# A change to a kernel

A Trainium2 kernel in raw Bass. Each change is traced through the code before it is run; then its result is given, and at the end why.

## The inputs

From the reference program:

~~~python
D_MODEL = 1024
BATCH = 1
SEQ = 512
DEPTH = 1
HEAD_DIM = 64
FOX_HEADS = 8
FOX_W = FOX_HEADS * HEAD_DIM
CONV_WIDTH = 512
CONV_K = 3
NSA_HEADS = 8
NSA_KV_GROUPS = 2
NSA_W = NSA_HEADS * HEAD_DIM
NSA_KV_W = NSA_KV_GROUPS * HEAD_DIM
CMP_LEN = 32
CMP_STRIDE = 16
SEL_LEN = 64
SEL_TOP = 16
WIN = 512
Q_BLOCK = 128
D_FF = 2816
FFN_CONV_K = 3
N_BRANCH = 3
EPS = 1e-6
NEG_INF = -1e30
FORCE_BONUS = 1e4
IN_SIZES = (D_MODEL, D_MODEL, D_MODEL,
            FOX_W, FOX_W, FOX_W, FOX_HEADS,
            CONV_WIDTH, CONV_WIDTH, CONV_WIDTH,
            NSA_W,
            NSA_KV_W, NSA_KV_W,
            NSA_KV_W, NSA_KV_W,
            NSA_KV_W, NSA_KV_W,
            NSA_HEADS * 3)
IN_DIM = sum(IN_SIZES)
FOX_F_OFFSET = 3 * D_MODEL + 3 * FOX_W
kernel_name = 'hybrid_fox_shortconv_nsa_block'
~~~

The reference program's inputs, by name, type and shape:

~~~text
x: float32 [1, 512, 1024]
norm_mix_g: float32 [1, 1024]
w_in: float32 [1, 1024, 7456]
b_in: float32 [1, 7456]
cmp_pe_k: float32 [1, 32, 64]
cmp_w1_k: float32 [1, 2048, 64]
cmp_w2_k: float32 [1, 64, 64]
cmp_pe_v: float32 [1, 32, 64]
cmp_w1_v: float32 [1, 2048, 64]
cmp_w2_v: float32 [1, 64, 64]
sc_conv_w: float32 [1, 3, 512]
w_br_a: float32 [1, 512, 1024]
w_br_b: float32 [1, 512, 1024]
w_br_c: float32 [1, 512, 1024]
w_o: float32 [1, 1024, 1024]
norm_ffn_g: float32 [1, 1024]
w_up: float32 [1, 1024, 5632]
ffn_conv_w: float32 [1, 3, 2816]
w_down: float32 [1, 2816, 1024]
norm_final_g: float32 [1024]
~~~

## The kernel

This version passes the check below. Parts that the changes do not touch are left out, as marked.

~~~python
import concourse.bass as bass
from concourse import mybir
from contextlib import ExitStack
D_MODEL = 1024
SEQ = 512
HEAD_DIM = 64
FOX_HEADS = 8
NSA_HEADS = 8
BR_W = 512
D_FF = 2816
CMP_LEN = 32
CMP_STRIDE = 16
EPS = 1e-6
NEG = -8e30
SCALE = HEAD_DIM ** -0.5
P128 = 128
KT = D_MODEL // P128
QT = SEQ // P128
FT = D_FF // P128
PAIRS = FOX_HEADS // 2
CH = KT * P128
O_GA, O_GB, O_GC = 0, D_MODEL, 2 * D_MODEL
O_FQ = 3 * D_MODEL
O_FK = O_FQ + BR_W
O_FV = O_FK + BR_W
O_FF = O_FV + BR_W
O_CB = O_FF + FOX_HEADS
O_CC = O_CB + BR_W
O_CX = O_CC + BR_W
O_NQ = O_CX + BR_W
O_KC = O_NQ + BR_W
O_VC, O_KS, O_VS, O_KW, O_VW = (O_KC + P128 * n for n in range(1, 6))
O_NG = O_VW + P128
C_GATE = 0
C_FQ, C_FK = 24, 28
C_CB, C_CC, C_CX = 32, 36, 40
C_NQ = 44
C_NK = 48
C_SC = 52
C_GMIX, C_GFFN = 64, 72
C_PEK = 80
N_COLS1 = C_PEK + CMP_LEN
C_FFN = 0
C_PEV = 3 * FT
# ... lines 45 to 49 left out
N_FOX, T_FOX = 7, 7
N_CMP, T_CMP = N_FOX + 6 * PAIRS, T_FOX + 6 * PAIRS
N_NSA, T_NSA = N_CMP + 2, T_CMP + 2
N_MIX, T_MIX = N_NSA + 8 * PAIRS, T_NSA + 10 * PAIRS
N_WO, T_WO = N_MIX + 6, T_MIX + 10
N_UP, T_UP = N_WO + 8, T_WO + 8
N_DN, T_DN = N_UP + 2 * FT, T_UP + 2 * FT
N_END = N_DN + FT - 1
NSA_TILES = (0, 1, 2, 3, 5, 6, 7, 9)
Z_FOX = (1, 1)
Z_CMP = tuple(z + 3 * PAIRS for z in Z_FOX)
Z_NSA = tuple(z + 1 for z in Z_CMP)
Z_MIX = tuple(z + 5 * PAIRS for z in Z_NSA)
Z_WO = tuple(z + 5 for z in Z_MIX)
Z_UP = tuple(z + 4 for z in Z_WO)
MIX_ORDER = (("gc", 6), ("yc", 0), ("yc", 2), ("gc", 7), ("yc", 4), ("yc", 6))
BLK = 32
N_BLK = SEQ // CMP_STRIDE
CZ_W = 2 * N_BLK + 2
P_LEN = [P128 * (i + 1) for i in range(QT)]
P_OFF = [0, 128, 384, 768]
P_ALL = sum(P_LEN)
T_LEN = [SEQ - P128 * j for j in range(QT)]
T_OFF = [0, 512, 1024, 896]
def hybrid_block(nc, x, norm_mix_g, w_in, b_in, cmp_pe_k, cmp_w1_k, cmp_w2_k, cmp_pe_v, cmp_w1_v,
                 cmp_w2_v, sc_conv_w, w_br_a, w_br_b, w_br_c, w_o, norm_ffn_g, w_up, ffn_conv_w,
                 w_down, norm_final_g, out):
    F = mybir.dt.float32
    R = mybir.dt.float32r
    ACT = mybir.ActivationFunctionType
    ALU = mybir.AluOpType
    AX = mybir.AxisListType
# ... lines 82 to 85 left out
    with ExitStack() as ctx:
        def sb(name, shape, dt=F, scope=ctx):
            return scope.enter_context(nc.sbuf_tensor(name, shape, dt))
        def sem(name):
            return ctx.enter_context(nc.semaphore(name))
# ... lines 91 to 100 left out
        ident = sb("ident", [P128, P128])
# ... lines 102 to 109 left out
        with ExitStack() as s:
            x_in = sb("x_in", [P128, QT, D_MODEL], F, s)
            x_n = sb("x_n", [P128, QT, D_MODEL], F, s)
        with ExitStack() as s:
            v_f = sb("v_f", [P128, QT, BR_W], F, s)
            v2_f = sb("v2_f", [P128, QT, 2, P128], F, s)
        with ExitStack() as s:
            x2_t = sb("x2_t", [P128, QT, D_MODEL], F, s)
        br_hi = sb("br_hi", [P128, 2 * PAIRS, SEQ], R)
        with ExitStack() as s:
            x2_b = sb("x2_b", [P128, QT * D_MODEL], F, s)
        br_lo = sb("br_lo", [P128, 2 * PAIRS, SEQ], R)
        att = ExitStack()
        q_hi = sb("q_hi", [P128, SEQ], R, att)
        q_lo = sb("q_lo", [P128, SEQ], R, att)
        nk_hi = sb("nk_hi", [P128, 4, SEQ], R, att)
        nk_lo = sb("nk_lo", [P128, 4, SEQ], R, att)
        vn = sb("vn", [P128, 2, 2, QT, P128], R, att)
        with ExitStack() as s:
            rows1 = sb("rows1", [N_COLS1, P128], F, s)
# ... lines 130 to 183 left out
            g_a = sb("g_a", [P128, SEQ], F, s)
            g_b = sb("g_b", [P128, SEQ], F, s)
            alibi = sb("alibi", [P128, 2, SEQ], F, s)
            o_s = sb("o_s", [P128, SEQ], F, s)
            o_t = sb("o_t", [P128, SEQ], F, s)
        att.close()
        ffn = ExitStack()
        x2 = sb("x2", [P128, KT, SEQ], F, ffn)
        with ExitStack() as s:
            x_r = sb("x_r", [P128, QT, D_MODEL], F, s)
        act_hi = sb("act_hi", [P128, FT, SEQ], R, ffn)
        act_lo = sb("act_lo", [P128, FT, SEQ], R, ffn)
        x_sq = sb("x_sq", [P128, SEQ], F, ffn)
        x_acc = sb("x_acc", [P128, SEQ], F, ffn)
        rstd = sb("rstd", [P128, SEQ], F, ffn)
        u_t = sb("u_t", [P128, SEQ + 2], F, ffn)
        u_c = sb("u_c", [P128, SEQ], F, ffn)
        v_t = sb("v_t", [P128, SEQ], F, ffn)
        g_out = sb("g_out", [P128, D_MODEL], F, ffn)
        ffn.close()
        S = [ctx.enter_context(nc.psum_tensor(f"s_bank{n}", [P128, SEQ], F)) for n in range(5)]
        O = ctx.enter_context(nc.psum_tensor("o_bank", [P128, SEQ], F))
        Z = [ctx.enter_context(nc.psum_tensor(f"z_bank{n}", [P128, SEQ], F)) for n in range(2)]
        banks = [*S, O, *Z]
        x2_dram = nc.dram_tensor("x2_scratch", [SEQ, D_MODEL], F, kind="Internal").ap()
        cum_dram = nc.dram_tensor("cum_scratch", [FOX_HEADS, SEQ], F, kind="Internal").ap()
# ... lines 210 to 252 left out
        o_saved = sem("o_saved"); o_sum = sem("o_sum"); o_mid = sem("o_mid")
        cz_ready = sem("cz_ready"); hid_done = sem("hid_done"); hid_ready = sem("hid_ready"); sel_ready = sem("sel_ready"); hid_sum = sem("hid_sum")
        gelu_done = sem("gelu_done")
        cmp_done = sem("cmp_done"); cmp_hi = sem("cmp_hi"); cmp_lo = sem("cmp_lo")
        c_scored = sem("c_scored"); c_step = sem("c_step"); c_exp = sem("c_exp")
        c_ready = sem("c_ready"); c_t = sem("c_t"); c_t_hi = sem("c_t_hi"); c_t_lo = sem("c_t_lo")
        alibi_ready = sem("alibi_ready"); alibi_scaled = sem("alibi_scaled")
        mix_done = sem("mix_done"); gb_used = sem("gb_used")
        mix_hi = sem("mix_hi"); mix_lo = sem("mix_lo")
        xr_loaded = sem("xr_loaded"); xr_t = sem("xr_t"); xr_copied = sem("xr_copied");
        xg_hi = sem("xg_hi"); xg_lo = sem("xg_lo"); sq_done = sem("sq_done"); acc_done = sem("acc_done")
        ss_done = sem("ss_done"); rs_sqrt = sem("rs_sqrt"); rs_ready = sem("rs_ready")
        u_ready = sem("u_ready"); u_w2 = sem("u_w2"); u_step = sem("u_step"); u_silu = sem("u_silu")
        uv_done = sem("uv_done"); act_hi_done = sem("act_hi_done"); act_lo_done = sem("act_lo_done")
        down_done = sem("down_done"); x2_turned = sem("x2_turned"); x2_stored = sem("x2_stored"); x2_loaded = sem("x2_loaded")
        last_loaded = sem("last_loaded"); last_hi_done = sem("last_hi_done"); last_lo_done = sem("last_lo_done")
        y_added = sem("y_added"); y_sqd = sem("y_sqd"); y_ms = sem("y_ms"); y_sqrt = sem("y_sqrt"); y_rs = sem("y_rs")
        g_loaded = sem("g_loaded")
        y_gained = sem("y_gained"); y_low = sem("y_low"); y_high = sem("y_high"); y_stored = sem("y_stored")
# ... lines 272 to 274 left out
        N_CONST = 17
        x_bank = [S[4], O, Z[0], S[3], S[0], S[1], S[2], Z[1]]
        v2_bank = x_bank[0:QT]
        def pt_part(tile, b):
            if b < 4:
                return tile[:, b // 2, SEQ * (b % 2):SEQ * (b % 2) + SEQ], S[b][:, :]
            return tile[:, :, 2 * SEQ:P_ALL], S[4][:, :].rearrange("p (a q) -> p a q", a=2)
# ... lines 282 to 286 left out
        def _(sp):
            def view(slot, k):
                return raw[:, slot, :].rearrange("p (k m) -> p k m", k=k)
            def raw_free(n):
                if not isinstance(n, int) or n >= 2:
                    sp.wait_ge(lo_split, n - 1)
            def load8(n, slot, src, col):
                raw_free(n)
                for h in range(2):
                    sp.dma_start(view(slot, KT)[:, 4 * h:4 * h + 4, :],
                                 src[:, 4 * h:4 * h + 4, ds(col, P128)]).then_inc(raw_loaded[slot], 16)
            def load_nq(n, slot, t):
                raw_free(n)
                for g in range(2):
                    sp.dma_start(view(slot, KT)[:, :, 64 * g:64 * g + 64],
                                 w_k[:, :, ds(O_NQ + 256 * g + HEAD_DIM * t, HEAD_DIM)]).then_inc(raw_loaded[slot], 16)
            def load_ab(n, slot, m):
                raw_free(n)
                for b in range(2):
                    sp.dma_start(view(slot, KT)[:, 4 * b:4 * b + 4, :],
                                 w_br[b].rearrange("(k p) n -> p k n", p=P128)[:, :, ds(P128 * m, P128)]) \
                        .then_inc(raw_loaded[slot], 16)
# ... lines 309 to 313 left out
            for t in range(QT):
                sp.dma_start(x_in[:, t, :], x_v[:, t, :]).then_inc(x_loaded[t], 16)
            def load_v2(n, logits):
                k0, k1 = V2_K[n]
                to = raw[:, n % 2, 0:V2_W * (k1 - k0)].rearrange("p (k m) -> p k m", m=V2_W)
                if logits:
                    cols, done = ((V2_V, O_FF, FOX_HEADS), (V2_V + FOX_HEADS, O_NG, 3 * NSA_HEADS)), lg_loaded[n]
                else:
                    cols, done = ((0, O_VS, P128), (P128, O_VW, P128)), raw_loaded[n % 2]
                for c, o, m in cols:
                    sp.dma_start(to[:, :, c:c + m], w_k[:, k0:k1, o:o + m]).then_inc(done, 16)
# ... lines 325 to 335 left out
            def load_v(n):
                raw_free(n)
                for kk in range(2):
                    sp.dma_start(view(n % 2, 2)[:, kk, :], w_k[:, 2 * (n - N_V2) + kk, O_FV:O_FF]).then_inc(raw_loaded[n % 2], 16)
# ... lines 340 to 364 left out
                def load_w1(b):
                    for g in range(2):
                        for h in range(2):
                            sp.dma_start(w1[64 * g:64 * g + 64, b, ds(4 * i, 4), h, :],
                                         (cmp_w1_k, cmp_w1_v)[b][0].rearrange("(h r d) m -> h d r m", h=2, d=HEAD_DIM)[h, :, ds(4 * i, 4), :]) \
                                .then_inc(w1_loaded, 16)
# ... lines 371 to 398 left out
            def load_yc(n, m):
                raw_free(n)
                for g in range(2):
                    sp.dma_start(view(n % 2, 4)[64 * g:64 * g + 64, :, :],
                                 w_br[2].rearrange("(g t d) n -> g d t n", g=2, d=HEAD_DIM)[g, :, :, P128 * m:P128 * (m + 2)]) \
                        .then_inc(raw_loaded[n % 2], 16)
            n = N_MIX
            for step in MIX_ORDER:
                if step[0] == "yc":
                    load_yc(n, step[1])
                else:
                    load8(n, n % 2, w_k, O_GC + P128 * step[1])
                n += 1
                if step == ("yc", 2):
                    sp.wait_ge(pv_done, 2 * PAIRS + 1)
                    for t in range(QT):
                        sp.dma_start(x_r[:, t, :], x_v[:, t, :]).then_inc(xr_loaded, 16)
            for m in range(KT):
                load8(n, n % 2, wo_k, P128 * m)
                n += 1
            def load_up(i):
                load8(N_UP + 2 * i, 1, up_k, P128 * i)
                load8(N_UP + 2 * i + 1, 0, up_k, D_FF + P128 * i)
            for i in range(3):
                load_up(i)
            sp.wait_ge(x2_turned, KT)
            by_block = x2_dram.rearrange("t c -> (t c)").rearrange("(j n a i) -> a j n i", j=BLK, n=P128, a=4)
            for a in range(4):
                sp.dma_start(by_block[a], x2_b[BLK * a:BLK * a + BLK, :].rearrange("p (n i) -> p n i", i=BLK)).then_inc(x2_stored, 16)
            for i in range(3, 6):
                load_up(i)
# ... lines 430 to 434 left out
            def load_down(n, slot, j):
                raw_free(n)
                for h in range(2):
                    sp.dma_start(view(slot, 2)[:, h, :], w_down[ds(P128 * j, P128), BR_W * h:BR_W * h + BR_W]) \
                        .then_inc(raw_loaded[slot], 16)
            load_down(N_DN, 1, 0)
            load_down(N_DN + 1, 0, 1)
            sp.wait_ge(tile_done, T_DN)
            sp.dma_start(last_raw[:, :], w_down[P128 * (FT - 1):P128 * FT, :]).then_inc(last_loaded, 16)
            with sp.Fori(1, FT // 2 - 1) as i:
                load_down(N_DN + 2 * i, 1, 2 * i)
                load_down(N_DN + 2 * i + 1, 0, 2 * i + 1)
            load_down(N_END - 1, (N_END - 1) % 2, FT - 2)
            sp.dma_start(g_out[:, :], norm_final_g.rearrange("(a n) -> a n", a=1).to_broadcast([P128, D_MODEL])).then_inc(g_loaded, 16)
            out_v = out[0].rearrange("(t p) n -> p t n", p=P128)
            for t in range(QT):
# ... lines 451 to 456 left out
        def _(pool):
            def split_lo(slot, n, wide=CH):
                pool.wait_ge(hi_split, n + 1)
                pool.tensor_tensor(w_lo[:, slot, 0:wide], raw[:, slot, 0:wide], w_hi[:, slot, 0:wide].bitcast(F), ALU.subtract) \
                    .then_inc(lo_split, 1)
            pool.memset(rows1[:, HEAD_DIM:P128], 0.0).then_inc(rows_zero, 1)
            pool.memset(rows2[:, HEAD_DIM:P128], 0.0).then_inc(rows_zero, 1)
            pool.memset(ident[:, :], 0.0).then_inc(consts, 1)
            pool.memset(ones[:, :], 1.0).then_inc(consts, 1)
            pool.wait_ge(consts, 1)
# ... lines 467 to 490 left out
            def split_lo_v2(n):
                split_lo(n % 2, n, V2_W * (V2_K[n][1] - V2_K[n][0]))
# ... lines 493 to 522 left out
            pool.wait_ge(pv_done, PAIRS + 1)
            pool.wait_ge(conv_lo, PAIRS + 1)
            pool.wait_ge(cmp_done, 2)
            for a in range(2):
                pool.iota(alibi[:, a, :], [[1, SEQ]], base=P128 - SEQ, channel_multiplier=-1,
                          allow_small_or_imprecise_dtypes=True).then_inc(alibi_ready, 1)
            pool.wait_ge(alibi_ready, 2)
            pool.affine_select(out=alibi[:, :, :], in_=alibi[:, :, :], compare_op=ALU.is_ge, fill=64 * NEG,
                               base=SEQ - P128, pattern=[[0, 2], [-1, SEQ]], channel_multiplier=1).then_inc(alibi_ready, 1)
            with pool.Fori(0, (N_END - 1 - N_NSA - 2) // 2) as i:
                split_lo(1, N_NSA + 2 * i + 2)
                split_lo(0, N_NSA + 2 * i + 3)
            pool.wait_ge(last_hi_done, 1)
            pool.tensor_tensor(last_lo[:, :], last_raw[:, :], last_hi[:, :].bitcast(F), ALU.subtract).then_inc(last_lo_done, 1)
            split_lo(1, N_END - 1)
        @block.tensor
        def _(pe):
            def mm3(out, w, r, first, last):
                pe.matmul(out, w[0], r[0], start=first, stop=False)
                pe.matmul(out, w[0], r[1], start=False, stop=False)
                return pe.matmul(out, w[1], r[0], start=False, stop=last)
            def wt(slot, k, k_tiles=KT, m=0):
                wide = CH // k_tiles
                o = k * wide + m
                return w_hi[:, slot, o:o + P128], w_lo[:, slot, o:o + P128]
            def project(slot, z, n, z_count, act=(h_hi, h_lo), ready=None):
                pe.wait_ge(z_free[z], z_count)
                pe.wait_ge(lo_split, n + 1)
                for k in range(KT):
                    if ready:
                        pe.wait_ge(ready, k + 1)
                    mm = mm3(Z[z][:, :], wt(slot, k), (act[0][:, k, :], act[1][:, k, :]), k == 0, k == KT - 1)
                mm.then_inc(tile_done, 1)
            def branch(slot, z, n, z_count, br, k0):
                pe.wait_ge(z_free[z], z_count)
                pe.wait_ge(lo_split, n + 1)
                for k in range(PAIRS):
                    mm = mm3(Z[z][:, :], wt(slot, k0 + k), (br_hi[:, br + k, :], br_lo[:, br + k, :]), k == 0, k == PAIRS - 1)
                mm.then_inc(tile_done, 1)
            def scores(kh, kl, pair, saved=None):
                def qk(heads, i, place):
                    for part in range(3):
                        for a in heads:
                            rows, toks = slice(64 * a, 64 * a + 64), slice(P128 * i, P128 * i + P128)
                            bank, col = place[a]
                            mm = pe.matmul(S[bank][:, col:col + P_LEN[i]], (q_hi, q_hi, q_lo)[part][rows, toks],
                                           (kh, kl, kh)[part][rows, 0:P_LEN[i]], start=(part == 0), stop=(part == 2))
                            if part == 2 and i != 2:
                                mm.then_inc(a1_scored if heads == (0,) else scored, 1)
                if saved is None:
                    qk((0,), 1, {0: (0, 0)})
# ... lines 574 to 582 left out
                def pt(a, j, bank, col):
                    for i in range(j, QT):
                        mm = pe.transpose(S[bank][:, col + P128 * (i - j):col + P128 * (i - j + 1)],
                                          p_f[:, a, P_OFF[i] + P128 * j:P_OFF[i] + P128 * (j + 1)], ident[:, :])
                    return mm
# ... lines 588 to 594 left out
            def product(v, pair, first, last):
                for b, tiles in enumerate((((0, 0),), ((0, 1), (0, 3)), ((1, 0),), ((1, 1), (1, 3)), ((0, 2), (1, 2)))):
                    pe.wait_ge(pt_lo_done, 5 * pair + b + 1 + 1)
                    for a, j in tiles:
                        o = T_OFF[j]
                        to = (O, S[0])[a][:, P128 * j:SEQ]
                        pe.matmul(to, v[:, a, j, :], pt_hi[:, a, o:o + T_LEN[j]], start=first[a] and j == 0, stop=False)
                        mm = pe.matmul(to, v[:, a, j, :], pt_lo[:, a, o:o + T_LEN[j]], start=False, stop=last[a] and j == 2)
                return mm
            for done in (pv_done, c_t):
                pe.sem_inc(done, 1)
            def x_tile(k, t):
                return pe.transpose(x_bank[k][:, P128 * t:P128 * t + P128], x_n[:, t, P128 * k:P128 * k + P128], ident[:, :])
# ... lines 608 to 742 left out
                    pe.wait_ge(o_lo_done, 2 * PAIRS + 1)
                    for mt in range(2):
                        pe.wait_ge(z_free[tau % 2], Z_MIX[tau % 2] + tau // 2)
                        for k in range(PAIRS):
                            mm = mm3(Z[tau % 2][:, :], wt(n % 2, k, 4, P128 * mt), (c_hi[:, k, :], c_lo[:, k, :]),
                                     k == 0, k == PAIRS - 1)
                        mm.then_inc(tile_done, 1)
                        tau += 1
                n += 1
            pe.wait_ge(xr_loaded, 16 * QT)
            for m in range(KT):
                if m >= 4:
                    pe.wait_ge(xr_copied, m - 3)
                for t in range(QT):
                    mm = pe.transpose(S[m % 4][:, P128 * t:P128 * t + P128], x_r[:, t, P128 * m:P128 * m + P128], ident[:, :])
                mm.then_inc(xr_t, 1)
                project((N_WO + m) % 2, m % 2, N_WO + m, Z_WO[m % 2] + m // 2, (br_hi, br_lo),
                        None if m else mix_lo)
            project(1, 0, N_UP, Z_UP[0], ready=xg_lo)
            pe.wait_ge(acc_done, KT)
            pe.matmul(S[4][:, :], ones[:, :], x_acc[:, :], start=True, stop=True).then_inc(ss_done, 1)
            project(0, 1, N_UP + 1, Z_UP[1])
            with pe.Fori(1, FT) as i:
                project(1, 0, N_UP + 2 * i, Z_UP[0] + i)
                project(0, 1, N_UP + 2 * i + 1, Z_UP[1] + i)
            def down(j, t, h, whi, wlo, first, last):
                toks, cols = slice(P128 * t, P128 * t + P128), slice(BR_W * h, BR_W * h + BR_W)
                return mm3(banks[2 * t + h][:, :], (act_hi[:, j, toks], act_lo[:, j, toks]), (whi[:, cols], wlo[:, cols]), first, last)
            for j in range(FT - 2):
# ... lines 772 to 774 left out
                for t in range(QT):
                    for h in range(2):
                        if j == 0 and t == QT - 1:
                            pe.wait_ge(z_free[h], Z_UP[h] + FT)
                        mm = down(j, t, h, w_hi[:, n % 2, :], w_lo[:, n % 2, :], j == 0, False)
                mm.then_inc(tile_done, 1)
            n = N_END - 1
            pe.wait_ge(lo_split, n + 1)
            pe.wait_ge(last_lo_done, 1)
            pe.wait_ge(act_lo_done, FT + 1)
            for t in range(QT):
                for h in range(2):
                    down(FT - 2, t, h, w_hi[:, n % 2, :], w_lo[:, n % 2, :], False, False)
                    down(FT - 1, t, h, last_hi, last_lo, False, True).then_inc(down_done, 1)
        @block.scalar
        def _(act):
            def split_hi(slot, n, tiles):
                act.wait_ge(raw_loaded[slot], 32 * (n // 2) + 32)
                wide = CH
                if n < N_V2:
                    act.wait_ge(lg_loaded[n], 32)
                    wide = V2_W * (V2_K[n][1] - V2_K[n][0])
                if tiles:
                    act.wait_ge(tile_done, tiles)
                act.activation(w_hi[:, slot, 0:wide], raw[:, slot, 0:wide], ACT.Copy).then_inc(hi_split, 1)
            def split_hi_in_loop(slot, loads, tiles):
                act.wait_ge(raw_loaded[slot], 32 * loads)
                act.wait_ge(tile_done, tiles)
                act.activation(w_hi[:, slot, :], raw[:, slot, :], ACT.Copy).then_inc(hi_split, 1)
            def evac_hi(dst, src, done, bias=0.0):
                act.activation(dst, src, ACT.Identity, bias=bias).then_inc(done, 1)
            def exponentials(pair, a):
                act.wait_ge(neg_ready, pair + 1)
                for i in range(QT):
                    t = p_f[:, a, P_OFF[i]:P_OFF[i] + P_LEN[i]]
                    act.activation(t, t, ACT.Exp, bias=neg_mx[:, a, i:i + 1], accum_out=p_sum[:, a, i:i + 1]).then_inc(exp_done, 1)
            def pt_high(pair):
                for b in range(5):
                    act.wait_ge(pt_ready, 5 * pair + b + 1)
                    dst, src = pt_part(pt_hi, b)
                    act.activation(dst, src, ACT.Copy).then_inc(pt_hi_done, 1)
            act.wait_ge(eps_ready, 1)
            act.activation(act_cell[:, 0:1], eps_c[:, :], ACT.Sqrt)
            for t in range(QT):
                act.wait_ge(x_loaded[t], 16)
                act.activation(x_n[:, t, :], x_in[:, t, :], ACT.Square, accum_out=stat[:, 0, t:t + 1]).then_inc(x_ss, 1)
                act.wait_ge(x_ss, t + 1)
                act.activation(stat[:, 2, t:t + 1], stat[:, 0, t:t + 1], ACT.Sqrt, bias=eps_c[:, :], scale=1.0 / D_MODEL).then_inc(x_sqrt, 1)
# ... lines 823 to 853 left out
            def gate_c(m, z, tiles):
                act.wait_ge(tile_done, tiles)
                act.activation(g_c[:, m, :], Z[z][:, :], ACT.Tanh, bias=half_b[:, 16 + m:17 + m], scale=0.5).then_inc(z_free[z], 1)
            def fox_q(i):
                act.wait_ge(tile_done, T_FOX + 6 * i + 1)
                evac_hi(q_hi[:, :], Z[0][:, :], q_hi_done, cols1[:, ds(C_FQ + i, 1)])
                split_hi_in_loop(1, 3 * i + 5, T_FOX + 6 * i + 1)
            def fox_pair(i, last):
                T, L = T_FOX + 6 * i, 3 * i
# ... lines 863 to 907 left out
            def nsa_q(i):
                T, L = T_NSA + 10 * i, 4 * i + N_NSA // 2
                act.wait_ge(tile_done, T + 1)
                evac_hi(q_hi[:, :], Z[0][:, :], q_hi_done, cols1[:, ds(C_NQ + i, 1)])
                split_hi_in_loop(1, L + 2, T + 1)
# ... lines 913 to 919 left out
            def nsa_pair(i, first):
                T, L = T_NSA + 10 * i, 4 * i + N_NSA // 2
# ... lines 922 to 925 left out
                def tanh_gate(dst, z, col):
                    act.activation(dst, Z[z][:, :], ACT.Tanh, bias=half_b[:, col], scale=0.5).then_inc(z_free[z], 1)
# ... lines 928 to 941 left out
                act.wait_ge(c_t, i + 1 + 1)
                act.activation(c_pt_hi[:, :], O[0:64, :], ACT.Copy).then_inc(c_t_hi, 1)
                act.wait_ge(z_free[1], z1 + 2)
                act.wait_ge(tile_done, T + 6)
                tanh_gate(g_a[:, :], 1, ds(2 * i + 1, 1))
                split_hi_in_loop(1, L + 4, T + 6)
                act.wait_ge(pv_s_done, i + 1)
                act.activation(o_s[:, :], S[0][:, :], ACT.Copy).then_inc(o_saved, 1)
                exponentials(PAIRS + 2 * i + 1, 0)
                exponentials(PAIRS + 2 * i + 1, 1)
# ... lines 952 to 959 left out
                act.wait_ge(pv_done, PAIRS + i + 1 + 1)
                act.activation(c_hi[0:64, i, :], O[0:64, :], ACT.Copy).then_inc(o_hi_done, 1)
                act.wait_ge(o_sum, 2 * i + 1)
                act.activation(c_hi[64:P128, i, :], o_s[64:P128, :], ACT.Copy).then_inc(o_hi_done, 1)
            nsa_pair(0, True)
            with act.Fori(1, PAIRS) as i:
                nsa_pair(i, False)
            def mix_high(m):
                act.wait_ge(mix_done, m + 1)
                act.activation(br_hi[:, m, :], mix[:, m, :], ACT.Copy, scale=0.5).then_inc(mix_hi, 1)
            n, tau = N_MIX, 0
            pending = []
# ... lines 972 to 978 left out
                    tau += 1
                else:
                    tau += 2
                    pending = [m, m + 1]
                n += 1
            for mt in pending:
                mix_high(mt)
            for m in range(KT):
                split_hi((N_WO + m + 1) % 2, N_WO + m + 1, T_WO + m)
                act.wait_ge(xr_t, m + 1)
                act.activation(x2[:, m, :], S[m % 4][:, :], ACT.Copy).then_inc(xr_copied, 1)
                act.wait_ge(z_free[m % 2], Z_WO[m % 2] + m // 2 + 1)
                act.activation(h_hi[:, m, :], x2[:, m, :], ACT.Copy, scale=cols1[:, C_GFFN + m:C_GFFN + m + 1]).then_inc(xg_hi, 1)
            split_hi((N_UP + 1) % 2, N_UP + 1, T_UP)
            act.wait_ge(ss_done, 1)
            act.activation(rstd[:, :], S[4][:, :], ACT.Sqrt, bias=eps_c[:, :], scale=1.0 / D_MODEL).then_inc(rs_sqrt, 1)
            act.activation(act_cell[:, 3:4], eps_c[:, :], ACT.Silu)
            def up_pair(i):
                T, L = T_UP + 2 * i, i + N_UP // 2
                split_hi_in_loop(1, L + 2, T + 1)
                act.wait_ge(u_ready, i + 1)
                act.wait_ge(act_lo_done, i + 1)
                act.activation(u_c[:, :], u_t[:, 2:SEQ + 2], ACT.Copy, scale=cols2[:, ds(C_FFN + 2 * FT + i, 1)]).then_inc(u_w2, 1)
                act.wait_ge(u_step, 2 * i + 2 + 1)
                act.activation(u_c[:, :], u_c[:, :], ACT.Silu).then_inc(u_silu, 1)
                split_hi_in_loop(0, L + 3, T + 2)
                act.wait_ge(uv_done, i + 1)
                act.activation(act_hi[:, i, :], u_c[:, :], ACT.Copy).then_inc(act_hi_done, 1)
            with act.Fori(0, FT) as i:
                up_pair(i)
            T, L = T_DN, N_DN // 2
# ... lines 1010 to 1012 left out
            act.wait_ge(last_loaded, 16)
            act.activation(last_hi[:, :], last_raw[:, :], ACT.Copy).then_inc(last_hi_done, 1)
            split_hi(1, N_END - 1, T_DN + FT - 3)
            act.activation(act_cell[:, 4:5], eps_c[:, :], ACT.Sqrt)
            def square(t, h):
                act.wait_ge(y_added, 2 * t + h + 1)
                act.activation(x2[:, 2 * t + h, :], y_out[:, t, BR_W * h:BR_W * h + BR_W], ACT.Square, accum_out=stat[:, h, t:t + 1]).then_inc(y_sqd, 1)
            def root(t):
                act.wait_ge(y_ms, t + 1)
                act.wait_ge(y_sqd, 2 * t + 2)
                act.activation(stat[:, 3, t:t + 1], stat[:, 1, t:t + 1], ACT.Sqrt, bias=stat[:, 2, t:t + 1], scale=1.0 / D_MODEL).then_inc(y_sqrt, 1)
            def scale_low(t):
                act.wait_ge(y_gained, t + 1)
                act.wait_ge(y_rs, t + 1)
                act.activation(y_out[:, t, 0:BR_W], y_out[:, t, 0:BR_W], ACT.Copy, scale=stat[:, 3, t:t + 1]).then_inc(y_low, 1)
            for t in range(QT):
                square(t, 0)
# ... lines 1030 to 1035 left out
        def _(dve):
            def sub_lo(dst, src, bias, hi, done):
                dve.scalar_tensor_tensor(dst, src, bias, hi.bitcast(F), ALU.add, ALU.subtract).then_inc(done, 1)
            def pt_low(pair):
                for b in range(5):
                    dve.wait_ge(pt_hi_done, 5 * pair + b + 1)
                    if b == 0:
                        dve.wait_ge(pt_ready, 5 * pair + 5)
                    dst, src = pt_part(pt_lo, b)
                    hi, _ = pt_part(pt_hi, b)
                    dve.tensor_tensor(dst, src, hi.bitcast(F), ALU.subtract).then_inc(pt_lo_done, 1)
            score_at = {(0, 3): (4, 0, 1), (1, 3): (2, 0, 2), (0, 2): (1, 0, 3), (0, 0): (1, P_LEN[2], 3),
                        (1, 2): (3, 0, 4), (1, 0): (3, P_LEN[2], 4), (0, 1): (0, 0, 5), (1, 1): (0, P_LEN[1], 5)}
            def mask_tile(a, i, k0, k1, bias, top):
                bank, col, _ = score_at[a, i]
                return dve.tensor_tensor_reduce(p_f[:, a, P_OFF[i] + k0:P_OFF[i] + k1], S[bank][:, col + k0:col + k1],
                                                bias, SCALE, -3e38, ALU.add, ALU.max, top)
            def wait_scores(pair, a, i):
                n = score_at[a, i][2]
                if (a, i) in ((0, 3), (0, 2), (1, 3), (1, 2), (0, 1)):
                    dve.wait_ge(scored, 5 * pair + n)
                    dve.memset(wait_cell[:, n - 1:n], 0.0)
            def invert(pair, a):
                dve.wait_ge(exp_done, 8 * pair + 4 * a + 4)
                dve.reciprocal(p_inv[:, a, :], p_sum[:, a, :]).then_inc(inv_ready, 1)
            def normalise(a):
                for i in range(QT):
                    t = p_f[:, a, P_OFF[i]:P_OFF[i] + P_LEN[i]]
                    op = dve.tensor_scalar(t, t, p_inv[:, a, i:i + 1], None, ALU.mult)
                op.then_inc(normed, 1)
# ... lines 1066 to 1113 left out
            def fox_q_lo(i):
                dve.wait_ge(q_hi_done, i + 1)
                sub_lo(q_lo[:, :], Z[0][:, :], cols1[:, ds(C_FQ + i, 1)], q_hi[:, :], z_free[0])
            def fox_pair(i, last):
                T = T_FOX + 6 * i
# ... lines 1119 to 1196 left out
            with dve.Fori(0, PAIRS) as i:
                T = T_NSA + 10 * i
                z0, z1 = Z_NSA[0] + 5 * i, Z_NSA[1] + 5 * i
                def softmax_scores(pair):
                    for a, t in score_at:
                        wait_scores(pair, a, t)
                        op = mask_tile(a, t, 0, P_LEN[t], alibi[:, a, SEQ - P_LEN[t]:SEQ], mx[:, a, t:t + 1])
                    op.then_inc(masked, 1)
                    dve.wait_ge(masked, pair + 1 + 1)
                    dve.tensor_scalar(neg_mx[:, :, :], mx[:, :, :], -1.0, None, ALU.mult).then_inc(neg_ready, 1)
                def gated_norm(pair, br):
                    for a in range(2):
                        invert(pair, a)
                        dve.wait_ge(inv_ready, 4 * pair - 2 * PAIRS + 2 * a + 1)
                        g = gates[:, br, 4 * a:4 * a + 4, :][:, ds(i, 1), :].rearrange("p h t -> p (h t)")
                        dve.tensor_tensor(p_inv[:, a, :], p_inv[:, a, :], g, ALU.mult).then_inc(inv_ready, 1)
                        dve.wait_ge(inv_ready, 4 * pair - 2 * PAIRS + 2 * a + 2)
                        normalise(a)
# ... lines 1215 to 1241 left out
                def gated(m, t, z_a, z_b):
                    dve.wait_ge(z_free[1], z_a)
                    dve.wait_ge(tile_done, t + 1)
                    dve.scalar_tensor_tensor(mix[:, m, :], g_a[:, :], 1.0, Z[1][:, :], ALU.add, ALU.mult).then_inc(z_free[1], 1)
                    dve.wait_ge(z_free[0], z_b)
                    dve.wait_ge(tile_done, t + 2)
                    dve.scalar_tensor_tensor(g_b[:, :], g_b[:, :], 1.0, Z[0][:, :], ALU.add, ALU.mult).then_inc(z_free[0], 1)
                    dve.wait_ge(z_free[1], z_a + 1)
                    dve.wait_ge(z_free[0], z_b + 1)
                    dve.tensor_tensor(mix[:, m, :], mix[:, m, :], g_b[:, :], ALU.add).then_inc(gb_used, 1)
                gated(2 * i, T + 3, z1 + 1, z0 + 2)
                pt_low(PAIRS + 2 * i)
# ... lines 1254 to 1266 left out
                dve.wait_ge(o_saved, i + 1)
                dve.tensor_tensor(o_s[low, :], S[0][low, :], o_s[low, :], ALU.add).then_inc(o_sum, 1)
                dve.tensor_tensor(o_t[low, :], S[0][top, :], o_s[top, :], ALU.add).then_inc(o_sum, 1)
                dve.wait_ge(o_hi_done, 2 * PAIRS + 2 * i + 1)
                dve.tensor_tensor(c_lo[top, i, :], O[top, :], c_hi[top, i, :].bitcast(F), ALU.subtract).then_inc(o_mid, 1)
# ... lines 1272 to 1276 left out
                dve.wait_ge(o_sum, 2 * i + 2)
                dve.tensor_tensor(c_lo[low, i, :], o_t[low, :], c_lo[low, i, :].bitcast(F), ALU.add).then_inc(o_lo_done, 1)
            tau = 0
            for kind, m in MIX_ORDER:
# ... lines 1281 to 1283 left out
                for mt in (m, m + 1):
# ... lines 1285 to 1287 left out
                    g = g_c[:, mt, :]
                    dve.scalar_tensor_tensor(g, g, 1.0, Z[z][:, :], ALU.add, ALU.mult).then_inc(z_free[z], 1)
                    dve.wait_ge(z_free[z], Z_MIX[z] + tau // 2 + 1)
                    dve.tensor_tensor(mix[:, mt, :], mix[:, mt, :], g, ALU.add).then_inc(mix_done, 1)
                    tau += 1
                for mt in (m, m + 1):
                    dve.wait_ge(mix_hi, mt + 1)
                    dve.scalar_tensor_tensor(br_lo[:, mt, :], mix[:, mt, :], 0.5, br_hi[:, mt, :].bitcast(F),
                                             ALU.mult, ALU.subtract).then_inc(mix_lo, 1)
            for m in range(KT):
                z = m % 2
                dve.wait_ge(xr_copied, m + 1)
                dve.wait_ge(tile_done, T_WO + m + 1)
                dve.tensor_tensor(x2[:, m, :], Z[z][:, :], x2[:, m, :], ALU.add).then_inc(z_free[z], 1)
                dve.wait_ge(z_free[z], Z_WO[z] + m // 2 + 1)
                dve.wait_ge(xg_hi, m + 1)
                dve.scalar_tensor_tensor(h_lo[:, m, :], x2[:, m, :], cols1[:, C_GFFN + m:C_GFFN + m + 1], h_hi[:, m, :].bitcast(F),
                                         ALU.mult, ALU.subtract).then_inc(xg_lo, 1)
                if m:
                    dve.wait_ge(acc_done, m)
                sq = x_sq if m else x_acc
                dve.tensor_tensor(sq[:, :], x2[:, m, :], x2[:, m, :], ALU.mult).then_inc(sq_done if m else acc_done, 1)
                if m:
                    dve.wait_ge(sq_done, m)
                    dve.tensor_tensor(x_acc[:, :], x_acc[:, :], x_sq[:, :], ALU.add).then_inc(acc_done, 1)
            dve.memset(u_t[:, 0:2], 0.0).then_inc(rs_ready, 1)
            dve.wait_ge(rs_sqrt, 1)
            dve.reciprocal(rstd[:, :], rstd[:, :]).then_inc(rs_ready, 1)
            for m in range(KT):
                dve.transpose(x2_b[:, :].rearrange("p (b m i) -> p m b i", m=KT, i=BLK)[:, m, :, :],
                              x2[:, m, :].rearrange("p (j b) -> p b j", j=BLK)).then_inc(x2_turned, 1)
            dve.wait_ge(rs_ready, 2)
            with dve.Fori(0, FT) as i:
                T = T_UP + 2 * i
                dve.wait_ge(u_step, 2 * i + 1)
                dve.wait_ge(tile_done, T + 1)
                dve.tensor_tensor(u_t[:, 2:SEQ + 2], Z[0][:, :], rstd[:, :], ALU.mult).then_inc(z_free[0], 1)
                dve.wait_ge(z_free[0], Z_UP[0] + i + 1)
                dve.memset(u_t[:, 0:2], 0.0).then_inc(u_ready, 1)
                dve.wait_ge(u_w2, i + 1)
                for tap in (1, 0):
                    dve.scalar_tensor_tensor(u_c[:, :], u_t[:, tap:SEQ + tap], cols2[:, ds(C_FFN + FT * tap + i, 1)], u_c[:, :],
                                             ALU.mult, ALU.add).then_inc(u_step, 1)
                    dve.wait_ge(u_step, 2 * i + 2 - tap + 1)
                dve.wait_ge(tile_done, T + 2)
# ... lines 1333 to 1338 left out
            def add_residual(t, h):
                cols = slice(BR_W * h, BR_W * h + BR_W)
                dve.wait_ge(down_done, 2 * t + h + 1)
                dve.tensor_tensor(y_out[:, t, cols], banks[2 * t + h][:, :], x2_t[:, t, cols], ALU.add).then_inc(y_added, 1)
            def gain_low(t):
                dve.wait_ge(y_sqd, 2 * t + 1)
                dve.tensor_scalar(stat[:, 2, t:t + 1], stat[:, 0, t:t + 1], 1.0 / D_MODEL, EPS, ALU.mult, ALU.add).then_inc(y_ms, 1)
                dve.tensor_tensor(y_out[:, t, 0:BR_W], y_out[:, t, 0:BR_W], g_out[:, 0:BR_W], ALU.mult).then_inc(y_gained, 1)
            def scale_high(t):
                dve.wait_ge(y_sqrt, t + 1)
                dve.reciprocal(stat[:, 3, t:t + 1], stat[:, 3, t:t + 1]).then_inc(y_rs, 1)
                dve.wait_ge(y_rs, t + 1)
                dve.scalar_tensor_tensor(y_out[:, t, BR_W:D_MODEL], y_out[:, t, BR_W:D_MODEL], stat[:, 3, t:t + 1], g_out[:, BR_W:D_MODEL],
                                         ALU.mult, ALU.mult).then_inc(y_high, 1)
# ... lines 1353 to 1361 left out
_INS = ["x", "norm_mix_g", "w_in", "b_in", "cmp_pe_k", "cmp_w1_k", "cmp_w2_k", "cmp_pe_v", "cmp_w1_v",
        "cmp_w2_v", "sc_conv_w", "w_br_a", "w_br_b", "w_br_c", "w_o", "norm_ffn_g", "w_up", "ffn_conv_w",
        "w_down", "norm_final_g"]
def kernel(**inputs):
# ... lines 1366 to 1371 left out
    for name in _INS:
        a = np.ascontiguousarray(inputs[name])
        arrays[f"in_{name}"] = a
        args.append(nc.dram_tensor(f"in_{name}", a.shape, mybir.dt.from_np(a.dtype), kind="ExternalInput").ap())
    out = nc.dram_tensor("out_0", (1, SEQ, D_MODEL), mybir.dt.float32, kind="ExternalOutput").ap()
# ... lines 1377 to 1380 left out
~~~

## The check

Each version is built for the chip and then run in the instruction-level simulator with its race detector on. The run must end, and the outputs must be finite and agree with the reference within bounds. A version can fail by a data race, a semaphore race, a deadlock, NaN or inf, wrong values, a read of memory that it has not written, or a refusal by the build. The simulator fills memory that was never written with NaN and refuses most reads of bytes that still belong to an earlier tile. The race detector takes semaphore waits and drains, with what follows from them, as order. Queue order serves between TensorE's matmuls and transposes, except in the row-tile case below; on another engine it does not order a compute instruction's write after an earlier compute instruction's read, whatever the distance. It also counts as data races, when nothing orders them, two engines on one PSUM bank and 32-partition quadrant, reads included; two matmuls from different row tiles of one tiling mode into one bank and quadrant; and two Pool instructions in which different Q7 cores both read or both write the same 16 partitions, the cores being counted from each operand's start partition. A wait on an engine's compute instruction covers its earlier compute instructions. Most reads of SBUF or PSUM bytes last written under another tensor's name are refused, padding included.

## Change 1, to the kernel above

~~~diff
--- before.py
+++ after.py
@@ -116,8 +116,6 @@
         with ExitStack() as s:
             x2_t = sb("x2_t", [P128, QT, D_MODEL], F, s)
         br_hi = sb("br_hi", [P128, 2 * PAIRS, SEQ], R)
-        with ExitStack() as s:
-            x2_b = sb("x2_b", [P128, QT * D_MODEL], F, s)
         br_lo = sb("br_lo", [P128, 2 * PAIRS, SEQ], R)
         att = ExitStack()
         q_hi = sb("q_hi", [P128, SEQ], R, att)
@@ -190,10 +188,13 @@
         ffn = ExitStack()
         x2 = sb("x2", [P128, KT, SEQ], F, ffn)
         with ExitStack() as s:
-            x_r = sb("x_r", [P128, QT, D_MODEL], F, s)
+            x_b = sb("x_b", [P128, QT * D_MODEL], F, s)
         act_hi = sb("act_hi", [P128, FT, SEQ], R, ffn)
+        with ExitStack() as s:
+            act_lo_ahead = sb("act_lo_ahead", [P128, FT - KT, SEQ], R, s)
+            x2_b = sb("x2_b", [P128, QT * D_MODEL], F, s)
         act_lo = sb("act_lo", [P128, FT, SEQ], R, ffn)
-        x_sq = sb("x_sq", [P128, SEQ], F, ffn)
+        x_sq = sb("x_sq", [P128, 2, SEQ], F, ffn)
         x_acc = sb("x_acc", [P128, SEQ], F, ffn)
         rstd = sb("rstd", [P128, SEQ], F, ffn)
         u_t = sb("u_t", [P128, SEQ + 2], F, ffn)
@@ -259,7 +260,7 @@
         alibi_ready = sem("alibi_ready"); alibi_scaled = sem("alibi_scaled")
         mix_done = sem("mix_done"); gb_used = sem("gb_used")
         mix_hi = sem("mix_hi"); mix_lo = sem("mix_lo")
-        xr_loaded = sem("xr_loaded"); xr_t = sem("xr_t"); xr_copied = sem("xr_copied");
+        xb_loaded = sem("xb_loaded"); xb_turned = sem("xb_turned")
         xg_hi = sem("xg_hi"); xg_lo = sem("xg_lo"); sq_done = sem("sq_done"); acc_done = sem("acc_done")
         ss_done = sem("ss_done"); rs_sqrt = sem("rs_sqrt"); rs_ready = sem("rs_ready")
         u_ready = sem("u_ready"); u_w2 = sem("u_w2"); u_step = sem("u_step"); u_silu = sem("u_silu")
@@ -411,8 +412,10 @@
                 n += 1
                 if step == ("yc", 2):
                     sp.wait_ge(pv_done, 2 * PAIRS + 1)
-                    for t in range(QT):
-                        sp.dma_start(x_r[:, t, :], x_v[:, t, :]).then_inc(xr_loaded, 16)
+                    by_block = x[0].rearrange("t c -> (t c)").rearrange("(j n a i) -> a j n i", j=BLK, n=P128, a=4)
+                    for a in range(4):
+                        sp.dma_start(x_b[BLK * a:BLK * a + BLK, :].rearrange("p (n i) -> p n i", i=BLK), by_block[a]) \
+                            .then_inc(xb_loaded, 16)
             for m in range(KT):
                 load8(n, n % 2, wo_k, P128 * m)
                 n += 1
@@ -529,9 +532,20 @@
             pool.wait_ge(alibi_ready, 2)
             pool.affine_select(out=alibi[:, :, :], in_=alibi[:, :, :], compare_op=ALU.is_ge, fill=64 * NEG,
                                base=SEQ - P128, pattern=[[0, 2], [-1, SEQ]], channel_multiplier=1).then_inc(alibi_ready, 1)
-            with pool.Fori(0, (N_END - 1 - N_NSA - 2) // 2) as i:
+            with pool.Fori(0, (N_WO - N_NSA - 2) // 2) as i:
                 split_lo(1, N_NSA + 2 * i + 2)
                 split_lo(0, N_NSA + 2 * i + 3)
+            split_lo(N_WO % 2, N_WO)
+            split_lo((N_WO + 1) % 2, N_WO + 1)
+            for m in range(KT):
+                split_lo((N_WO + m + 2) % 2, N_WO + m + 2)
+                if m:
+                    pool.wait_ge(sq_done, m + 1)
+                    pool.wait_ge(acc_done, m - 1)
+                    pool.tensor_tensor(x_acc[:, :], x_acc[:, :], x_sq[:, m % 2, :], ALU.add).then_inc(acc_done, 1)
+            with pool.Fori(0, (N_END - 1 - N_UP - 2) // 2) as i:
+                split_lo(1, N_UP + 2 * i + 2)
+                split_lo(0, N_UP + 2 * i + 3)
             pool.wait_ge(last_hi_done, 1)
             pool.tensor_tensor(last_lo[:, :], last_raw[:, :], last_hi[:, :].bitcast(F), ALU.subtract).then_inc(last_lo_done, 1)
             split_lo(1, N_END - 1)
@@ -749,17 +763,11 @@
                         mm.then_inc(tile_done, 1)
                         tau += 1
                 n += 1
-            pe.wait_ge(xr_loaded, 16 * QT)
             for m in range(KT):
-                if m >= 4:
-                    pe.wait_ge(xr_copied, m - 3)
-                for t in range(QT):
-                    mm = pe.transpose(S[m % 4][:, P128 * t:P128 * t + P128], x_r[:, t, P128 * m:P128 * m + P128], ident[:, :])
-                mm.then_inc(xr_t, 1)
                 project((N_WO + m) % 2, m % 2, N_WO + m, Z_WO[m % 2] + m // 2, (br_hi, br_lo),
                         None if m else mix_lo)
             project(1, 0, N_UP, Z_UP[0], ready=xg_lo)
-            pe.wait_ge(acc_done, KT)
+            pe.wait_ge(acc_done, KT - 1)
             pe.matmul(S[4][:, :], ones[:, :], x_acc[:, :], start=True, stop=True).then_inc(ss_done, 1)
             project(0, 1, N_UP + 1, Z_UP[1])
             with pe.Fori(1, FT) as i:
@@ -985,10 +993,11 @@
                 mix_high(mt)
             for m in range(KT):
                 split_hi((N_WO + m + 1) % 2, N_WO + m + 1, T_WO + m)
-                act.wait_ge(xr_t, m + 1)
-                act.activation(x2[:, m, :], S[m % 4][:, :], ACT.Copy).then_inc(xr_copied, 1)
                 act.wait_ge(z_free[m % 2], Z_WO[m % 2] + m // 2 + 1)
                 act.activation(h_hi[:, m, :], x2[:, m, :], ACT.Copy, scale=cols1[:, C_GFFN + m:C_GFFN + m + 1]).then_inc(xg_hi, 1)
+                if m > 2:
+                    act.wait_ge(acc_done, m - 2)
+                act.activation(x_sq[:, m % 2, :] if m else x_acc[:, :], x2[:, m, :], ACT.Square).then_inc(sq_done, 1)
             split_hi((N_UP + 1) % 2, N_UP + 1, T_UP)
             act.wait_ge(ss_done, 1)
             act.activation(rstd[:, :], S[4][:, :], ACT.Sqrt, bias=eps_c[:, :], scale=1.0 / D_MODEL).then_inc(rs_sqrt, 1)
@@ -1296,26 +1305,22 @@
                                              ALU.mult, ALU.subtract).then_inc(mix_lo, 1)
             for m in range(KT):
                 z = m % 2
-                dve.wait_ge(xr_copied, m + 1)
+                if m == 0:
+                    dve.wait_ge(xb_loaded, 16 * 4)
+                dve.transpose(x2[:, m, :].rearrange("p (j b) -> p b j", j=BLK),
+                              x_b[:, :].rearrange("p (b m i) -> p m b i", m=KT, i=BLK)[:, m, :, :]).then_inc(xb_turned, 1)
+                dve.wait_ge(xb_turned, m + 1)
                 dve.wait_ge(tile_done, T_WO + m + 1)
                 dve.tensor_tensor(x2[:, m, :], Z[z][:, :], x2[:, m, :], ALU.add).then_inc(z_free[z], 1)
                 dve.wait_ge(z_free[z], Z_WO[z] + m // 2 + 1)
                 dve.wait_ge(xg_hi, m + 1)
                 dve.scalar_tensor_tensor(h_lo[:, m, :], x2[:, m, :], cols1[:, C_GFFN + m:C_GFFN + m + 1], h_hi[:, m, :].bitcast(F),
                                          ALU.mult, ALU.subtract).then_inc(xg_lo, 1)
-                if m:
-                    dve.wait_ge(acc_done, m)
-                sq = x_sq if m else x_acc
-                dve.tensor_tensor(sq[:, :], x2[:, m, :], x2[:, m, :], ALU.mult).then_inc(sq_done if m else acc_done, 1)
-                if m:
-                    dve.wait_ge(sq_done, m)
-                    dve.tensor_tensor(x_acc[:, :], x_acc[:, :], x_sq[:, :], ALU.add).then_inc(acc_done, 1)
+                dve.transpose(x2_b[:, :].rearrange("p (b m i) -> p m b i", m=KT, i=BLK)[:, m, :, :],
+                              x2[:, m, :].rearrange("p (j b) -> p b j", j=BLK)).then_inc(x2_turned, 1)
             dve.memset(u_t[:, 0:2], 0.0).then_inc(rs_ready, 1)
             dve.wait_ge(rs_sqrt, 1)
             dve.reciprocal(rstd[:, :], rstd[:, :]).then_inc(rs_ready, 1)
-            for m in range(KT):
-                dve.transpose(x2_b[:, :].rearrange("p (b m i) -> p m b i", m=KT, i=BLK)[:, m, :, :],
-                              x2[:, m, :].rearrange("p (j b) -> p b j", j=BLK)).then_inc(x2_turned, 1)
             dve.wait_ge(rs_ready, 2)
             with dve.Fori(0, FT) as i:
                 T = T_UP + 2 * i
~~~

### Trace

**Step 1. The hunks in order.**
- Allocation: `x2_b` leaves the bytes of `br_lo`. `x_r` becomes `x_b`. `x2_b` now follows `act_lo_ahead` inside the later `act_lo` space. `x_sq` gains a second slot.
- Semaphores: `xr_loaded`, `xr_t` and `xr_copied` go; `xb_loaded` and `xb_turned` arrive.
- SP: four block loads from `x` into `x_b` replace four row loads.
- Pool: the split loop is cut in three, and seven adds into `x_acc` join it.
- PE: transposes through `S[0..3]` and their waits go; the `acc_done` target falls to `KT - 1`.
- ACT: the copy into `x2` goes; `Square` into `x_acc` or `x_sq[:, m % 2]` arrives.
- DVE: transposes from `x_b` into `x2`, squares and adds removed, `x2_b` transposes moved into the loop.

**Step 2. Does the block load place the right values?** The flat index is j·16384 + n·128 + a·32 + i. With n = 8b + m, the token is 16j + b and the column is 128m + 32a + i. So `x_b[32a+j, 256b+32m+i]` holds x[16j+b, 128m+32a+i]. The 32×32 transpose exchanges j and i within a quadrant, and the output view `"p (j b) -> p b j"` puts the value at `x2[32a+i, m, 16j+b]`. That is column 128m+32a+i at token 16j+b, as the residual needs. Both views are [128, 16, 32], and all 512 columns of each `x2[:, m, :]` are written. The operands are SBUF fp32 at partition 0, in 32-wide blocks as the Trainium skill describes for the VectorE transpose.

**Step 3. Is the DMA legal and awaited?** Each load has 32×128 runs of 128 bytes; 32 rows over 16 engines give 256 data descriptors each, far below 65,535. The destination's partition is dim 0. Four DMAs add 64 in all, and DVE waits `xb_loaded, 16 * 4`, so only full completion meets it.

**Step 4. Bytes of `x_b` and `x2`.** Relative to the start of `att`: `q_hi` 0–2 KiB, `q_lo` 2–4, `nk_hi` 4–12, `nk_lo` 12–20, `vn` 20–28. `x2` is 0–16 and `x_b` 16–32, exactly the former `x_r`. Can DVE overwrite `q_hi` or `nk_hi` while PE still scores? SP issues the loads after `pv_done, 2 * PAIRS + 1`, the last product, which is later on PE than those score matmuls; DVE waits for the loads. The chain closes `x2`. For `x_b`, the byte range and guarding wait equal those of the old load, so its start is ordered no more weakly. Later, `act_hi[0..7]` covers `x_b`; ACT writes it after `uv_done`, a DVE increment later than every `x_b` read.

**Step 5. New place of `x2_b`.** `act_hi` is 44 KiB, at 16–60. `act_lo_ahead` is 14·2 = 28 KiB, at 60–88; `x2_b` is 88–104, which is `act_lo[14..21]`. Were the attention scratch tensors in those bytes finished? The first `x2_b` write follows `tile_done, T_WO + 1`. PE issued that project's last matmul, which raises `tile_done`, only after `mix_lo` reached 8 and `lo_split` reached 72. Those waits cover earlier DVE and Pool work, while `mix_hi` behind `mix_lo` covers earlier ACT work. PE's own earlier reads are covered by `tile_done`. Attention is finished there.

**Step 6. Can `act_lo[14]` overwrite `x2_b` while its store still reads?** The act_lo write and SP's wait on `x2_stored` are in left-out lines. Printed SP order is `load_up(0..2)`, wait `x2_turned`, four stores, `load_up(3..5)`, then the hidden block, which must hold `load_up(6)` onward. Tile 14 of the up loop needs its own load, so a `x2_stored` wait ahead of those loads orders it through `raw_loaded`, `hi_split`, `lo_split` and `tile_done`. The hidden placement cannot be established here; the 14-tile offset fits it. This remains the only unclosed edge. `act_lo[14..21]` is written under its own name in the up loop before PE reads it in the down phase.

**Step 7. Earlier `x2_turned` and `x2_t`.** The old transposes came after `rs_sqrt`. Now the eighth comes after project m = 7 and its `h_lo`. `x2_t` covers `br_hi`, whose last PE reader is that project, so the eighth `x2_turned` still follows all its readers. Each new transpose into `x2_b` reads `x2` after DVE's wait on the add's `z_free`.

**Step 8. Pool counts.** N_NSA = 33, N_WO = 71, N_UP = 79, N_END = 144. The first loop has 18 trips: n = 35 to 70, slot 1 then 0. Next come 71 and 72; m = 0..7 gives 73 to 80; the last loop has 31 trips: 81 to 142. Then 143 follows as before. Every n appears once, in order, with slot n % 2.

**Step 9. `x_acc` and `x_sq`.** ACT m = 0 writes `x_acc` and `sq_done` becomes 1. Pool m = 1 waits for `sq_done` 2, which covers both squares, adds slot 1, and `acc_done` becomes 1. ACT m = 2 uses slot 0 for the first time. ACT m = 3 reuses slot 1 after `acc_done` 1. At m = 7 ACT waits for 5, the add that read slot 1. Pool m waits for its own add m−1 before the next read-modify-write. PE's target of 7 is the final add. `sq_done` has only ACT increments and `acc_done` only Pool ones. Pool's operands are SBUF fp32 starting at partition 0, so cores keep their own partitions.

**Step 10. Can the new mutual waits lock?** At ACT m = 3 the wait is for Pool add 1, preceded by split 74; ACT issued hi split 74 at m = 2. In general add m−2 needs split 71+m, issued by ACT at m−1. PE project m needs lo split 71+m, which Pool reaches after add m−3, depending only on project m−3. At the end, Pool m = 7 needs hi split 80; ACT issues it after the loop once `T_UP` is met, before waiting on `ss_done`. Project N_UP needs split 79, at Pool m = 6. No cycle appears. SP's `x2_turned` wait needs only DVE's WO loop, so it releases too.

**Step 11. Removed PE waits and PSUM.** `S[0..3]` no longer serve here, so `xr_t` and `xr_copied` lose no remaining user. The matmul into `S[4]` follows `mix_lo`, after every attention reader. ACT's `Square` reads `x2` after the same `z_free` wait as `h_hi`. `Square` is cheap filler arithmetic in fp32, and the sum is merely computed elsewhere.

**Step 12. Space.** The ffn group grows by 2 KiB from `x_sq`; the total cannot be formed with lines 91–109 left out.

**Step 13. Weighing.** No fault follows from the printed lines. The riskiest new access is `x2_b` under `act_lo[14..21]`: its start is closed by `dve.wait_ge(tile_done, T_WO + m + 1)`, while its end rests on SP's hidden order. `act_lo_ahead` defers the overlap to tile 14, well past `load_up(5)`. The forecast is a pass, with a race there as the main alternative.

Verdict before the run: it passes the check (chance of passing: 86 in 100).

### Result

The version passed the check. It also gave the right result on a Trainium2 chip.

## Why change 1 passed

A near version failed with a data race:

~~~text
RaceCondition: Single-core race (core 0)
WRITE(x2_b) without proper synchronization with prior op READ(br_lo) which is PE instruction #2632, but this WRITE is only synchronized with PE instructions through #2630.
Prior Instruction I-2511 :  PE Matmult out=[dt.float32@z_bank1_set:[[512, 128], [1, 512]]] in=[dt.float32r@br_lo_set:[[4096, 128], [1, 512]], dt.float32r@w_hi_set:[[2048, 128], [1, 128]]] start_tensor_calc=False stop_tensor_calc=False tile_size=(128, 128) tile_position=(0, 0) 
Current Instruction I-5070 : DVE StreamTranspose out=[dt.float32@x2_b_set:[[4096, 128], [256, 16], [1, 32]]] in=[dt.float32@x2_set:[[4096, 128], [1, 16], [16, 32]]]  update:S[x2_turned]++1
~~~

From that version to this one:

~~~diff
--- before.py
+++ after.py
@@ -117,6 +117,4 @@
             x2_t = sb("x2_t", [P128, QT, D_MODEL], F, s)
         br_hi = sb("br_hi", [P128, 2 * PAIRS, SEQ], R)
-        with ExitStack() as s:
-            x2_b = sb("x2_b", [P128, QT * D_MODEL], F, s)
         br_lo = sb("br_lo", [P128, 2 * PAIRS, SEQ], R)
         att = ExitStack()
@@ -193,4 +191,7 @@
             x_b = sb("x_b", [P128, QT * D_MODEL], F, s)
         act_hi = sb("act_hi", [P128, FT, SEQ], R, ffn)
+        with ExitStack() as s:
+            act_lo_ahead = sb("act_lo_ahead", [P128, FT - KT, SEQ], R, s)
+            x2_b = sb("x2_b", [P128, QT * D_MODEL], F, s)
         act_lo = sb("act_lo", [P128, FT, SEQ], R, ffn)
         x_sq = sb("x_sq", [P128, 2, SEQ], F, ffn)
~~~

The place most likely to break is the `x2_b` transpose, moved from after the `m` loop into it. Before the change it stood behind `dve.wait_ge(rs_sqrt, 1)`. ACT raises that after `ss_done`, and PE reaches `ss_done` only after all eight `w_o` projects, so `br_lo` was dead.

Inside the loop DVE has only `tile_done, T_WO + m + 1`, while project m+1 may still read `br_lo`. The near version kept `x2_b` on those bytes. Its message names DVE StreamTranspose I-5070 writing `x2_b` against PE read #2632 of `br_lo`, with DVE synchronized only through #2630. The reader writes `z_bank1` with `w_hi`, the second product of an `mm3`. Likely #2630 ends an even project and #2632 lies in the next one; the message gives no m.

This version puts `x2_b` behind `act_lo_ahead`, `[P128, FT - KT, SEQ]`: 14 × 2 KiB, so it covers `act_lo[14..21]`. The bytes' attention users are finished once project 0 has waited for `mix_lo`, before the first transpose. The deciding rule, from the check as stated and the message, is that a compute instruction's overwrite needs waits or drains, or what follows from them, that order it after every earlier reader of the bytes on another engine. That the up loop's tile 14 writes after the stores rests on SP lines left out; the simulator reported no race there. The chip run was right.

The trace in hindsight. Step 5 decided it: `tile_done, T_WO + m + 1` behind `mix_lo` frees the new bytes. Recounted: 16 + 44 + 28 = 88 KiB, `x2_b` at 88–104, `act_lo[14..21]`; `lo_split` 72 for n = 71; Pool's 36, 10 and 62 splits (18 trips of two, ten single, 31 trips of two) cover 35 to 142 once each; `acc_done` ends at 7.

Step 6 rested on left-out SP lines: its "must hold `load_up(6)` onward" follows from the printed calls, which stop at `load_up(5)`, but where the `x2_stored` wait stands is a guess. The pass settles, in the simulator, the doubt about the store against `act_lo[14]`; it does not show which hidden line orders them. Step 7 treats the old overlap of `x2_t` with `br_hi` but never says that `br_lo`, the former home of `x2_b`, would have raced; that is the near version's fault.

To carry over. When a write moves from after a loop into it, recheck whose bytes its buffer reuses: a wait on iteration m's result does not cover reads by iteration m+1 of the bytes' earlier tensor.
